# A change to a kernel

A Trainium2 kernel in Tile. Each change is traced through the code before it is run; then its result is given, and at the end why.

## The inputs

From the reference program:

~~~python
D_MODEL = 1024
BATCH = 1
SEQ = 512
DEPTH = 2
D_MIX = 1024
M_HEADS = 4
M_HEAD_DIM = 96
M_WIDTH = M_HEADS * M_HEAD_DIM
M_CHUNK = 128
CONV_WIDTH = 4
A_HEADS = 6
A_NOPE = 64
A_ROPE = 32
A_QK_DIM = A_NOPE + A_ROPE
A_V_DIM = 64
A_WIDTH = A_HEADS * A_V_DIM
A_Q_RANK = 256
A_KV_RANK = 128
ROPE_THETA = 10000.0
Q_BLOCK = 128
C_GROUPS = 4
C_GROUP_DIM = 64
C_WIDTH = C_GROUPS * C_GROUP_DIM
C_CHUNK = 128
IN_SIZES = (M_WIDTH, M_WIDTH, M_WIDTH, M_WIDTH, M_HEADS, M_HEADS,
            A_Q_RANK, A_KV_RANK, A_ROPE, C_WIDTH, C_WIDTH)
D_IN = 4 * M_WIDTH + 2 * M_HEADS + A_Q_RANK + A_KV_RANK + A_ROPE + 2 * C_WIDTH
N_GROUPS = 4
EXPERTS_PER_GROUP = 8
N_EXPERTS = N_GROUPS * EXPERTS_PER_GROUP
TOP_K = 2
D_EXPERT = 256
MOE_BLOCK = 256
EPS = 1e-6
D_MIX_2 = D_MODEL
DN_HEADS = 4
DN_DK = 128
DN_DV = 128
DN_CONV = 4
DN_CHUNK = 64
DN_WIDTH = DN_HEADS * DN_DV
DN_KEY_WIDTH = DN_HEADS * DN_DK
GLA_HEADS = 4
GLA_DK = 64
GLA_DV = 128
GLA_GATE_RANK = 16
GLA_TAU = 16.0
def setup_inputs(seed=0):
    out = dict(first_inputs(seed))
    for name, value in second_inputs(seed + 1).items():
        if name != "x":
            out[name + "_2"] = value
    return out
def setup_inputs(seed=0):
    import zlib
    import numpy as np
    out = dict(_drawn_inputs(seed))
    spreads = {}
    factors = {'m_conv_b': 3.524,
     'a_q_norm': 3.674,
     'a_q_head_norm': 4.794,
     'a_k_head_norm': 3.794,
     'c_v_norm': 7.804,
     'mix_out_norm': 2.816,
     'b_group': 8.0,
     'b_expert': 4.661,
     'gla_gate_b_2': 5.212,
     'dn_norm_g_2': 8.0,
     'gla_norm_g_2': 8.0}
    for name, (base, spread) in spreads.items():
        noise = np.random.default_rng([zlib.crc32(name.encode()), seed]).standard_normal(out[name].shape)
        drawn = base * np.exp(spread * noise) if base else spread * noise
        out[name] = jnp.asarray(drawn.astype(out[name].dtype))
    for name, factor in factors.items():
        out[name] = (out[name] * factor).astype(out[name].dtype)
    return out
~~~

## The kernel

This version passes the check below. Parts that the changes do not touch are left out, as marked.

~~~python
# ... lines 1 to 3 stand in the diff
import concourse.tile as tile
from concourse import mybir
from concourse._compat import with_exitstack
F32 = mybir.dt.float32
F32R = mybir.dt.float32r
BF16 = mybir.dt.bfloat16
I32 = mybir.dt.int32
U8 = mybir.dt.uint8
U32 = mybir.dt.uint32
AF = mybir.ActivationFunctionType
OP = mybir.AluOpType
AX = mybir.AxisListType
PSUM = bass.MemoryType.PSUM
DRAM = bass.MemoryType.DRAM
D = 1024
S = 512
NT = 4
KT = 8
NEG = -1e30
EPS = 1e-6
MH, MD = 4, 96
MW = MH * MD
AH, AQK, AN, AR, AV = 6, 96, 64, 32, 64
AW = AH * AV
# ... lines 28 to 51 stand in the diff
        s += c
        while c:
            o = b % 128
            m = 64 if o % 64 == 0 and c >= 64 else 32
            if o == 0:
                groups.append([])
            groups[-1].append((o, m, p))
            b, c = b + m, c - m
    return [base[p] for p in range(NE)], groups
BASE, GROUPS = _slots()
ALPHA = (2.0 * 2) ** 0.25
def bc(ap, shape):
    return ap.to_broadcast(list(shape))
class Kernel:
    def __init__(self, ctx, tc, a, out, dbg=None):
# ... lines 67 to 69 left out
        self.staged = None
        self.turn = 0
        self.cp = ctx.enter_context(tc.tile_pool(name="const", bufs=1))
        self.ps = ctx.enter_context(tc.tile_pool(name="ps", bufs=1, space=PSUM))
        self.dp = ctx.enter_context(tc.tile_pool(name="dp", bufs=1, space=DRAM))
        self.hp = ctx.enter_context(tc.tile_pool(name="hT", bufs=1))
    def acc(self, p=128, n=512, shape=None, dtype=F32):
        return self.ps.tile(shape or [p, n], dtype, tag="acc", name="acc", bufs=3)
    def mx(self, shape, dtype=F32):
        return self.ps.tile(shape, dtype, tag="mx", name="mx", bufs=5)
    def row_bcast(self, pool, src, n, name, **kw):
        t = pool.tile([128, n], F32, name=name, **kw)
        self.nc.sync.dma_start(out=t, in_=bass.AP(tensor=src.tensor, offset=src.offset, ap=[[0, 128], [1, n]]))
        return t
    def constants_first(self):
        nc, cp = self.nc, self.cp
        self.cos = cp.tile([128, NT, 16], F32, name="cos")
        self.sin = cp.tile([128, NT, 16], F32, name="sin")
        self.ident = cp.tile([128, 128], F32, name="ident")
        self.half = cp.tile([128, 1], F32, name="half")
        self.again = cp.tile([128, 2, KT], F32, name="again")
        with self.tc.tile_pool(name="rope", bufs=1) as tp:
            rows = tp.tile([16, 128], F32, name="arows")
            nc.scalar.dma_start(out=rows, in_=self.a["attn_norm"].rearrange("l (k p) -> (l k) p", p=128))
            self.rope_base(tp)
            ip = tp.tile([128, 128], I32, name="ip")
            nc.gpsimd.iota(ip, pattern=[[1, 128]], base=0, channel_multiplier=-1)
            nc.vector.tensor_scalar(self.ident, ip, 0.0, None, op0=OP.is_equal)
            p = self.mx([128, 16])
            nc.tensor.transpose(p, rows, self.ident[0:16, 0:16])
            nc.vector.tensor_copy(self.again.rearrange("p l k -> p (l k)"), p)
        nc.vector.memset(self.half, -0.5)
    def constants(self):
        nc, cp = self.nc, self.cp
        V = nc.vector
        self.ident_bf = cp.tile([128, 128], BF16, name="ident_bf")
        self.upper = cp.tile([128, 128], F32, name="upper")
        self.supper_bf = cp.tile([128, 128], BF16, name="supper_bf")
        self.ones_bf = cp.tile([128, 128], BF16, name="ones_bf")
        self.ones = cp.tile([128, 128], F32, name="ones")
        self.mask_row = cp.tile([128, 128], BF16, name="mask_row")
# ... lines 111 to 117 stand in the diff
        self.lvl = cp.tile([128, 6, 32], U8, name="lvl")
        self.par = cp.tile([128, 2], F32, name="par")
        self.par8 = cp.tile([128, 2], U8, name="par8")
        with self.tc.tile_pool(name="ctmp", bufs=1) as tp:
            ip = tp.tile([128, 128], I32, name="ip")
            nc.gpsimd.iota(ip, pattern=[[1, 128]], base=0, channel_multiplier=-1)
            V.tensor_scalar(self.upper, ip, 0.0, None, op0=OP.is_ge)
            V.tensor_scalar(self.mask_row, ip, 0.0, NEG, op0=OP.is_gt, op1=OP.mult)
            V.tensor_scalar(self.mask_col, ip, 0.0, NEG, op0=OP.is_lt, op1=OP.mult)
            V.tensor_copy(self.ident_bf, self.ident)
            V.tensor_scalar(self.supper_bf, ip, 0.0, None, op0=OP.is_gt)
            V.memset(self.ones_bf, 1.0)
# ... lines 130 to 137 stand in the diff
            for e in range(NST):
                nc.gpsimd.memset(self.keyc[:, e:e + 1], 65536.0 * (NST - e))
            for p in range(NE):
                b, c = BASE[p]
                nc.gpsimd.memset(self.tab[:, 0, p:p + 1], float(b))
                nc.gpsimd.memset(self.tab[:, 1, p:p + 1], float(c))
            jj = tp.tile([128, 32], I32, name="jj")
            nc.gpsimd.iota(jj, pattern=[[0, 32]], base=0, channel_multiplier=1)
            V.tensor_scalar(jj, jj, 31, None, op0=OP.bitwise_and)
            tt = tp.tile([128, 32], I32, name="tt")
            nc.gpsimd.iota(tt, pattern=[[1, 32]], base=0, channel_multiplier=0)
            xo = tp.tile([128, 32], I32, name="xo")
            V.tensor_tensor(xo, jj, tt, op=OP.bitwise_xor)
            xf = tp.tile([128, 32], F32, name="xf")
            V.tensor_copy(xf, xo)
            up = tp.tile([128, 32], F32, name="up")
            V.tensor_tensor(up, jj, tt, op=OP.is_le)
            V.tensor_scalar(self.par[:, 1:2], jj[:, 0:1], 16.0, None, op0=OP.is_ge)
            V.tensor_scalar(self.par[:, 0:1], jj[:, 0:1], 16.0, None, op0=OP.is_lt)
            V.tensor_copy(self.par8, self.par)
            for i in range(6):
                lo = 0.0 if i == 0 else float(1 << (i - 1))
                hi = 0.0 if i == 0 else float((1 << i) - 1)
                eq = tp.tile([128, 32], F32, name="eq", tag="eq", bufs=2)
                V.tensor_scalar(eq, xf, hi, None, op0=OP.is_le)
                V.scalar_tensor_tensor(eq, xf, lo, eq, op0=OP.is_ge, op1=OP.mult)
                V.tensor_tensor(self.lvl[:, i], eq, up, op=OP.mult)
    def rsqrt(self, pool, src, n, scale, eps, tag):
        nc = self.nc
        if n <= 8:
            t = pool.tile([128, n], F32, name=tag + "_m", tag=tag + "_m")
            nc.vector.tensor_scalar(t, src, scale, eps, op0=OP.mult, op1=OP.add)
# ... lines 170 to 173 left out
        nc.vector.tensor_scalar(v, src, scale, eps, op0=OP.mult, op1=OP.add)
# ... lines 175 to 187 left out
    def transpose_split(self, rows, gain, ks=range(KT)):
        nc = self.nc
        hi, lo = self.split_tiles()
        for k in ks:
            p = self.mx([128, S])
            for t in range(NT):
                nc.tensor.transpose(p[:, t * 128:(t + 1) * 128], rows(t, k), self.ident)
            nc.scalar.activation(hi[:, k], p, AF.Copy, scale=gain(k))
            nc.vector.scalar_tensor_tensor(lo[:, k], p, gain(k), hi[:, k].bitcast(F32), op0=OP.mult, op1=OP.subtract)
        return hi, lo
    def split_tiles(self):
        return [self.hp.tile([128, KT, S], F32R, name="hT" + n, tag="hT" + n, bufs=1) for n in ("_hi", "_lo")]
    def transpose_tile(self, hT, t, rows, diag=None):
# ... lines 201 to 203 left out
        for k in range(0, KT, 4):
            p = self.mx([128, 4, 128])
            for j in range(4):
                r = rows[:, (k + j) * 128:(k + j + 1) * 128]
# ... lines 208 to 211 left out
            nc.scalar.activation(hi[:, k:k + 4, sl], p, AF.Copy)
            nc.vector.tensor_tensor(lo[:, k:k + 4, sl], p, hi[:, k:k + 4, sl].bitcast(F32), op=OP.subtract)
    def stage(self, srcs):
        n = sum(s.shape[1] for s in srcs)
        m = KT if n * KT <= 1024 else 4
        ws = []
        for k in range(0, KT, m):
            w = self.hp.tile([128, m, n], F32, name="st", tag="st", bufs=2)
# ... lines 220 to 224 left out
            ws.append(w)
        return ws
    def load_w(self, srcs, gain=None):
        nc = self.nc
        ws, self.staged = self.staged or self.stage(srcs), None
        m, n = ws[0].shape[1:]
        self.turn = 2 - self.turn
        hi, lo = (self.hp.tile([128, KT, n], F32R, name="w" + nm, tag="w%d" % (self.turn + i), bufs=1)
                  for i, nm in enumerate(("_hi", "_lo")))
        for i, w in enumerate(ws):
            sl = slice(m * i, m * i + m)
            if gain is None:
                nc.scalar.activation(hi[:, sl], w, AF.Copy)
                nc.vector.tensor_tensor(lo[:, sl], w, hi[:, sl].bitcast(F32), op=OP.subtract)
                continue
            for j in range(m):
                k = m * i + j
                nc.scalar.activation(hi[:, k], w[:, j], AF.Copy, scale=gain[:, k:k + 1])
                nc.vector.scalar_tensor_tensor(lo[:, k], w[:, j], gain[:, k:k + 1], hi[:, k].bitcast(F32),
                                               op0=OP.mult, op1=OP.subtract)
        return hi, lo
    def mm3(self, out, lhs, rhs, ks=range(KT)):
# ... lines 247 to 252 left out
    def proj_tok(self, hT, w, t, p, c0=0, c1=None, ks=range(KT)):
# ... lines 254 to 264 left out
    def conv_silu(self, pool, p, m, w, b, out):
        nc = self.nc
        acc = pool.tile([m, S], F32, name="cv_acc", tag="cv_acc", bufs=2)
        if b is None:
            nc.scalar.activation(acc, p, AF.Copy, scale=w(3))
        else:
            nc.scalar.activation(acc, p, AF.Identity, scale=w(3), bias=b)
        for j in range(1, 4):
            nc.vector.scalar_tensor_tensor(acc[:, j:], p[:, :S - j], w(3 - j), acc[:, j:], op0=OP.mult, op1=OP.add)
        th = pool.tile([m, S], F32, name="cv_th", tag="cv_th", bufs=1)
        nc.scalar.activation(th, acc, AF.Tanh)
        nc.vector.scalar_tensor_tensor(out, th, 1.0, acc, op0=OP.add, op1=OP.mult)
    def spill(self, x):
        xd = self.dp.tile([S, D], F32, name="xd", tag="xd", bufs=2)
# ... lines 279 to 285 left out
    def load_x(self, x, src, ts=range(NT)):
        for t in ts:
            self.nc.sync.dma_start(out=x[:, t], in_=src[t * 128:(t + 1) * 128])
    def params(self, tp):
        nc, a, cp = self.nc, self.a, self.cp
        names = (("mix_out_norm", KT), ("a_q_norm", 2), ("a_kv_norm", 1), ("ffn_norm", KT), ("gla_gate_b_2", 2),
                 ("dn_norm_g_2", 1), ("gla_norm_g_2", 1))
        n = 2 * sum(k for _, k in names)
        rows = tp.tile([n, 128], F32, name="prows")
        cols = cp.tile([128, n], F32, name="pcols")
        self.col, i = {}, 0
        for nm, k in names:
            nc.sync.dma_start(out=rows[i:i + 2 * k], in_=a[nm].rearrange("l (k p) -> (l k) p", p=128))
# ... lines 299 to 302 left out
        for src, r in ((a["m_conv_w"].rearrange("l j c -> (l j) c"), 0), (a["m_conv_b"], 8)):
            nc.sync.dma_start(out=mrows[r:r + src.shape[0]], in_=src)
        for i, nm in enumerate(heads):
            nc.sync.dma_start(out=mrows[10 + 2 * i:12 + 2 * i, 0:AQK], in_=a[nm])
        self.gb = cp.tile([128, 2, 8], F32, name="gb")
# ... lines 308 to 310 left out
        nc.tensor.transpose(p, rows, self.ident[0:n, 0:n])
# ... lines 312 to 316 left out
        self.cw = cp.tile([MD, 8, 10], F32, name="cw")
        nc.vector.tensor_scalar(self.cw, p[:, :, 0:10], 0.5, None, op0=OP.mult)
        self.hgc = cp.tile([AQK, 2, 2], F32, name="hgc")
# ... lines 320 to 327 left out
    def mix_layer(self, l, x, xp, xd):
        nc, a, tc = self.nc, self.a, self.tc
        with ExitStack() as st:
# ... lines 331 to 335 left out
            with tc.tile_pool(name=f"hn{l}", bufs=1) as hp:
# ... lines 337 to 344 left out
            if l == 0:
                w0 = self.load_w([w_in[:, 1536:1792]], self.again[:, l])
                self.staged = self.stage([w_in[:, 1792:1960]])
                with tc.tile_pool(name="prm", bufs=1) as tp:
# ... lines 349 to 356 left out
            with ExitStack() as s2:
                lp = s2.enter_context(tc.tile_pool(name=f"ml{l}", bufs=1))
                with ExitStack() as s3:
                    sp = s3.enter_context(tc.tile_pool(name=f"mla{l}", bufs=1))
                    cx = s3.enter_context(tc.tile_pool(name=f"cv{l}", bufs=1))
# ... lines 362 to 365 left out
                    M = self.mlstm_qk(l, mp, lp, cx, hT, w_in)
                with ExitStack() as s3:
                    cp = s3.enter_context(tc.tile_pool(name=f"mlc{l}", bufs=1))
# ... lines 369 to 372 left out
                    sc = self.mlstm_scan(cp, M, y)
# ... lines 374 to 383 left out
            rp = wst.enter_context(tc.tile_pool(name="rt%d" % l, bufs=1, side="right"))
            R = self.router_load(l, rp)
            wp = wst.enter_context(tc.tile_pool(name="wp%d" % l, bufs=1, side="right"))
            rq = st.enter_context(tc.tile_pool(name=f"rq{l}", bufs=1))
# ... lines 388 to 397 left out
            W = {p: self.expert_weights(l, p, wp) for p in range(min(NST, NW - 1))}
# ... lines 399 to 408 left out
    def head_norm(self, pool, src, y, heads, dh, tag, pre=None, gate=None, half=None):
# ... lines 410 to 427 left out
    def gating(self, l, mp, sp, hT, w_in, y):
        nc, a = self.nc, self.a
        ws = sp.tile([128, CG, 128], F32, name="ws")
# ... lines 431 to 527 left out
    def mla_in(self, l, mp, sp, hT, w_in, gt, w0):
# ... lines 529 to 561 left out
        for t in range(NT):
            sl = slice(t * 128, (t + 1) * 128)
            for i in range(2):
# ... lines 565 to 567 left out
                nc.scalar.activation(q[:, t, 3 * i:3 * i + 3].rearrange("p h d -> p (h d)"), p, AF.Copy,
                                     scale=rq[:, t:t + 1])
# ... lines 570 to 695 left out
    def mlstm_scan(self, sp, Mx, y):
# ... lines 697 to 703 left out
        nc.scalar.activation(ab, ab, AF.Exp, scale=-1.0)
# ... lines 705 to 724 left out
        M = sp.tile([4, S], F32, name="Mrow")
        mpv = sp.tile([4, NT + 1], F32, name="mpv")
        nc.vector.memset(mpv, 0.0)
        R = sp.tile([4, 2, S], F32, name="R")
# ... lines 729 to 737 left out
        for c in range(NT):
            nc.vector.scalar_tensor_tensor(bd[:, c], bc(M[:, None, c * 128:(c + 1) * 128], [4, 4, 128]), -1.0,
                                           bc(id4[:, :, None], [4, 4, 128]), op0=OP.mult, op1=OP.mult)
        pr = self.mx([128, 2, NT, 4])
        for i in range(2):
            for c in range(NT):
                nc.tensor.transpose(pr[:, i, c], R[:, i, c * 128:(c + 1) * 128], id4)
        E = sp.tile([128, 2, NT, 4], F32, name="E")
        nc.scalar.activation(E, pr, AF.Exp)
        ar = sp.tile([4, 2, NT], F32, name="ar")
        Ml = M.rearrange("p (c l) -> p c l", c=NT)[:, :, 127]
        nc.vector.tensor_tensor(ar[:, 0], mpv[:, 0:NT], Ml, op=OP.subtract)
# ... lines 750 to 760 left out
        yield
        Ws, Cs = [], [None]
        for c in range(NT):
# ... lines 764 to 767 left out
            W = sp.tile([128, 4, 128], F32, name="W", tag="W", bufs=4)
            for h in range(MH):
                nc.scalar.activation(W[:, h], pd[:, h], AF.Exp, bias=u_col[:, c, h:h + 1])
# ... lines 771 to 773 left out
            nc.vector.scalar_tensor_tensor(W, pS, MD ** -0.5, W, op0=OP.mult, op1=OP.mult)
            Ws.append(W)
            if c < NT - 1:
# ... lines 777 to 780 left out
                nc.scalar.activation(kt, pk, AF.Copy, scale=MD ** -0.5)
# ... lines 782 to 787 left out
                if c == 0:
                    nc.scalar.activation(C, pU, AF.Copy)
# ... lines 790 to 793 left out
                Cs.append(C)
        yield
        for c in range(NT):
# ... lines 797 to 801 left out
            if c:
# ... lines 803 to 805 left out
                for h in range(MH):
                    nc.scalar.activation(num[:, h], pI[:, h], AF.Copy, scale=E[:, 0, c, h:h + 1])
                nc.vector.tensor_tensor(num, pN, num, op=OP.add)
            else:
                nc.scalar.activation(num, pN, AF.Copy)
# ... lines 811 to 813 left out
            nc.vector.tensor_tensor(r, r, E[:, 1, c], op=OP.max)
# ... lines 815 to 820 left out
    def router_load(self, l, rp):
        nc, a = self.nc, self.a
        R = {}
        R["gain"] = gain = rp.tile([128, KT], F32, name="fg")
        nc.gpsimd.dma_start(out=gain, in_=a["ffn_norm"][l].rearrange("(p k) -> p k", k=KT))
        fc = self.col["ffn_norm"][:, l]
        wr = R["wr"] = rp.tile([128, KT, 40], F32, name="wr")
        nc.gpsimd.memset(wr[:, :, 4:8], 0.0)
        nc.gpsimd.dma_start(out=wr[:, :, 0:4], in_=a["w_group"][l].rearrange("(k p) g -> p k g", k=KT),
                            allow_slow_non_contiguous=True)
        nc.gpsimd.dma_start(out=wr[:, :, 8:40], in_=a["w_expert"][l].rearrange("(k p) g -> p k g", k=KT))
        nc.vector.tensor_tensor(wr, wr, bc(fc[:, :, None], [128, KT, 40]), op=OP.mult)
        b = R["b"] = rp.tile([128, 40], F32, name="rb")
        nc.gpsimd.memset(b[:, 4:8], -3e38)
        for src, c, n in ((a["b_group"][l], 0, 4), (a["b_expert"][l], 8, NE)):
            nc.gpsimd.dma_start(out=b[:, c:c + n], in_=bass.AP(tensor=src.tensor, offset=src.offset, ap=[[0, 128], [1, n]]))
# ... lines 837 to 839 left out
        R["E"] = rp.tile([128, 2, NT, NE], BF16, name="E")
        R["Es"] = rp.tile([128, NT, NE], BF16, name="Es")
        R["pc"] = self.mx([128, NE])
        R["pr"] = self.mx([128, NT, NE])
        return R
    def router_tile(self, mp, rp, R, x, t, part):
        nc = self.nc
        V = nc.vector
        ks = range(6) if part == 0 else range(6, KT)
        c0, c1 = 128 * ks[0], 128 * (ks[-1] + 1)
        if part == 0:
            R["xt"] = mp.tile([128, KT, 128], F32, name="rxt", tag="rxt", bufs=2)
            R["ss"] = rp.tile([128, 2], F32, name="rss", tag="rss", bufs=2)
            R["p"] = self.mx([128, 40])
        xt, ss, pl = R["xt"], R["ss"], R["p"]
        for i in range(0, len(ks), 4):
            kk = ks[i:i + 4]
            p = self.mx([128, len(kk), 128])
            for j, k in enumerate(kk):
                nc.tensor.transpose(p[:, j], x[:, t, k * 128:(k + 1) * 128], self.ident)
            if i or part:
                V.tensor_copy(xt[:, kk[0]:kk[-1] + 1], p)
            else:
                nc.scalar.activation(xt[:, kk[0]:kk[-1] + 1], p, AF.Copy)
        sq = mp.tile([128, 768], F32, name="rsq", tag="rsq", bufs=1)
        nc.scalar.activation(sq[:, 0:c1 - c0], x[:, t, c0:c1], AF.Square, accum_out=ss[:, part:part + 1])
        for k in ks:
            nc.tensor.matmul(pl, xt[:, k], R["wr"][:, k], start=(k == 0), stop=(k == KT - 1))
# ... lines 868 to 875 left out
        nc.scalar.activation(R["lg"][:, t], pl, AF.Copy, scale=r)
# ... lines 877 to 883 left out
        V.tensor_scalar(pen, self.iota[:, 0:4], fi[:, 0:1], NEG, op0=OP.not_equal, op1=OP.mult)
# ... lines 885 to 889 left out
        E = R["E"]
        for i in range(2):
            V.tensor_scalar(E[:, i, t], self.iota[:, 0:NE], fi[:, i:i + 1], None, op0=OP.is_equal)
        Es = R["Es"]
        V.tensor_tensor(Es[:, t], E[:, 0, t], E[:, 1, t], op=OP.add)
        for u in range(t):
            nc.tensor.matmul(R["pr"][:, t], self.ones_bf, Es[:, u], start=(u == 0), stop=False)
        nc.tensor.matmul(R["pr"][:, t], self.supper_bf, Es[:, t], start=(t == 0), stop=True)
        nc.tensor.matmul(R["pc"], self.ones_bf, Es[:, t], start=(t == 0), stop=(t == NT - 1))
    def split_rows(self, R, hT, x, t):
        nc = self.nc
        hi, lo = (h[:, :, t * 128:(t + 1) * 128] for h in hT)
        xv = x[:, t].rearrange("p (j k) -> p k j", k=KT)
        r = R["rs"][:, t:t + 1]
        for k in range(0, KT, 4):
            nc.scalar.activation(hi[:, k:k + 4], xv[:, k:k + 4], AF.Copy, scale=r)
            nc.vector.scalar_tensor_tensor(lo[:, k:k + 4], xv[:, k:k + 4], r, hi[:, k:k + 4].bitcast(F32),
                                           op0=OP.mult, op1=OP.subtract)
    def expert_weights(self, l, e, pool=None):
        nc, a = self.nc, self.a
        ws = []
        for i, (nm, k, n) in enumerate((("w1", KT, DE), ("w3", KT, DE), ("w2", 2, D))):
            if pool is None:
                w = self.hp.tile([128, k, n], F32, name=nm, tag="w%d" % i, bufs=1)
            else:
                w = pool.tile([128, k, n], F32, name=nm, tag=nm, bufs=NW - 1)
            if isinstance(e, int):
                nc.sync.dma_start(out=w, in_=a[nm][l, e].rearrange("(p k) f -> p k f", k=k))
            else:
                nc.sync.dma_start(out=w, in_=a[nm][l, bass.ds(e, 1)].rearrange("o (p k) f -> p (o k) f", k=k))
            ws.append(w)
        return ws
    def moe_layer(self, l, x, wp, W, R, hT, nxt=None):
        nc, a, tc = self.nc, self.a, self.tc
        V = nc.vector
        with ExitStack() as st:
            mp = st.enter_context(tc.tile_pool(name=f"moe{l}", bufs=1))
            gain, lg, pen, E, pc, pr = (R[k] for k in ("gain", "lg", "pen", "E", "pc", "pr"))
            hh, hl = hT
            def load(p, e):
# ... lines 930 to 978 stand in the diff
            own = mp.tile([NE, 4], F32, name="own")
            V.scalar_tensor_tensor(scr, key, 1.0, id32, op0=OP.mult, op1=OP.mult, accum_out=own[:, 0:1])
            V.tensor_scalar(scr, key, own[:, 0:1], 0.0, op0=OP.is_gt, op1=OP.add, accum_out=own[:, 1:2])
            poh = mp.tile([NE, NE], F32, name="poh")
            V.tensor_scalar(poh, self.iota[0:NE, 0:NE], own[:, 1:2], None, op0=OP.is_equal)
            order = mp.tile([1, NE + 1], I32, name="order")
            po = self.mx([1, NE])
            nc.tensor.matmul(po, self.pcol[0:NE], poh, start=True, stop=True)
            V.tensor_copy(order[:, 0:NE], po)
# ... lines 988 to 990 left out
            V.reduce_sum(cb, tb, axis=AX.X)
# ... lines 992 to 995 left out
            ov = mp.tile([128, NT, NE], BF16, name="ov")
            slot = mp.tile([128, 2, NT], F32, name="slot")
            V.tensor_tensor(ov, rank, bc(pb[:, 1:2, :], [128, NT, NE]), op=OP.is_ge)
            V.tensor_tensor(v, rank, bc(pb[:, 0:1, :], [128, NT, NE]), op=OP.add)
            V.scalar_tensor_tensor(v, ov, 1e6, v, op0=OP.mult, op1=OP.add)
            for i in range(2):
                sc = mp.tile([128, NT, NE], F32, name="sc", tag="sc", bufs=1)
                V.tensor_tensor(sc, v, E[:, i], op=OP.mult)
                V.reduce_sum(slot[:, i], sc, axis=AX.X)
            V.scalar_tensor_tensor(scr, cnt, 1.0, id32, op0=OP.mult, op1=OP.mult, accum_out=own[:, 2:3])
            V.tensor_tensor(own[:, 3:4], own[:, 2:3], cb[:, 1:2], op=OP.is_gt)
            pm = self.mx([1, 1])
            nc.tensor.matmul(pm, own[:, 3:4], self.ones[0:NE, 0:1], start=True, stop=True)
            V.tensor_copy(order[:, NE:], pm)
            tv = mp.tile([128, NT, 4], F32, name="tv")
            V.tensor_copy(tv[:, :, 0:1], self.tokv)
            V.tensor_copy(tv[:, :, 1], slot[:, 1])
# ... lines 1013 to 1042 stand in the diff
                g = mp.tile([m, 2, 128], F32, name="gg", tag="gg", bufs=1)
                V.scalar_tensor_tensor(g.rearrange("p k j -> p j k"), th.rearrange("p (j k) -> p j k", k=2), 0.5,
                                       ph[:, 1].rearrange("p (j k) -> p j k", k=2), op0=OP.mult, op1=OP.mult)
                return g
            def down(g, segs, m, tok, ws):
                pT = self.mx([128, 2, m])
                for k in range(2):
                    nc.tensor.transpose(pT[:, k], g[:, k], self.ident[0:m, 0:m])
                gT = mp.tile([128, 2, m], F32, name="gT", tag="gT", bufs=1)
                nc.scalar.activation(gT, pT, AF.Copy)
                to = mp.tile([m, 2, 256], F32R, name="to", tag="to", bufs=1)
                for i in range(2):
                    V.tensor_scalar(to[:, i], self.iota[0:m], 256.0 * i, tok, op0=OP.add, op1=OP.is_equal)
                yb = self.hp.tile([m, 2, D], F32R, name="yb", tag="w3", bufs=1)
                for h in range(2):
                    sl = slice(512 * h, 512 * h + 512)
                    py = self.mx([m, 512])
                    for k in range(2):
                        for c, n, w in segs:
                            nc.tensor.matmul(py[c:c + n], gT[:, k, c:c + n], w[2][:, k, sl],
                                             start=(k == 0), stop=(k == 1))
                    nc.scalar.activation(yb[:, 0, sl], py, AF.Copy, scale=ws)
                    V.scalar_tensor_tensor(yb[:, 1, sl], py, ws, yb[:, 0, sl].bitcast(F32), op0=OP.mult, op1=OP.subtract)
                return to.rearrange("p i n -> p (i n)"), yb
            def combine(to, yb):
                for t in range(NT):
                    for h in range(2):
                        sl = slice(512 * h, 512 * h + 512)
                        p = self.acc()
                        for i in range(2):
                            nc.tensor.matmul(p, to[:, t * 128:(t + 1) * 128], yb[:, i, sl], start=(i == 0), stop=(i == 1))
                        V.tensor_tensor(x[:, t, sl], p, x[:, t, sl], op=OP.add)
                        yield
            def loads(segs):
# ... lines 1077 to 1126 stand in the diff
        nc = self.nc
        V = nc.vector
        sh4, sh32 = [128, NT, 4], [128, NT, NE]
        gm = mp.tile([128, NT], F32, name="gm")
        V.reduce_max(gm, lg[:, :, 0:4], axis=AX.X)
        ge = mp.tile(sh4, F32, name="ge")
        V.tensor_tensor(ge, lg[:, :, 0:4], bc(gm[:, :, None], sh4), op=OP.subtract)
        nc.scalar.activation(ge, ge, AF.Exp)
        gs = mp.tile([128, NT], F32, name="gs")
        V.reduce_sum(gs, ge, axis=AX.X)
        V.reciprocal(gs, gs)
        V.scalar_tensor_tensor(ge, pen, 0.0, ge, op0=OP.is_equal, op1=OP.mult)
        gate = mp.tile([128, NT], F32, name="gate")
        V.reduce_sum(gate, ge, axis=AX.X)
        V.tensor_tensor(gate, gate, gs, op=OP.mult)
# ... lines 1142 to 1145 left out
        V.reduce_max(em, le, axis=AX.X)
        V.tensor_tensor(le, le, bc(em[:, :, None], sh32), op=OP.subtract)
        nc.scalar.activation(le, le, AF.Exp)
        for i in range(2):
            t32 = mp.tile(sh32, F32, name="t32", tag="sc", bufs=1)
            V.tensor_tensor(t32, le, E[:, i], op=OP.mult)
            V.reduce_sum(pw[:, i], t32, axis=AX.X)
# ... lines 1153 to 1155 left out
        V.tensor_tensor(pd, pd, gate, op=OP.mult)
        V.tensor_tensor(pw, pw, bc(pd[:, None, :], [128, 2, NT]), op=OP.mult)
    def hybrid_layer(self, l, x, xp, xd):
        nc, a, tc = self.nc, self.a, self.tc
        V = nc.vector
        with ExitStack() as st:
            mp = st.enter_context(tc.tile_pool(name=f"hyb{l}", bufs=1))
# ... lines 1163 to 1174 left out
            sm = mp.tile([24, S], F32, name="sm")
            nc.scalar.activation(sm, p, AF.Copy)
            with ExitStack() as s2:
                dp = s2.enter_context(tc.tile_pool(name=f"dn{l}", bufs=1))
                gp = s2.enter_context(tc.tile_pool(name=f"gla{l}", bufs=1))
                with ExitStack() as s3:
                    lp = s3.enter_context(tc.tile_pool(name=f"gll{l}", bufs=1))
                    G = self.gla_in(l, mp, gp, lp, hT, w_in, sm)
                    cx = s3.enter_context(tc.tile_pool(name=f"cv2{l}", bufs=1))
                    N = self.delta_in(l, mp, dp, cx, hT, w_in, sm)
                    self.gla_levels(lp, gp, G)
                with tc.tile_pool(name=f"dni{l}", bufs=1) as ip:
# ... lines 1187 to 1189 left out
                with tc.tile_pool(name=f"dns{l}", bufs=1) as sp:
# ... lines 1191 to 1203 left out
            with tc.tile_pool(name=f"ln{l}", bufs=1) as lp:
                lg = self.row_bcast(lp, a["ln_g_2"][l], D, "lng")
                lb = self.row_bcast(lp, a["ln_b_2"][l], D, "lnb")
                for c, t, w in self.out_order(a["w_out_2"][l]):
# ... lines 1208 to 1219 left out
                    V.tensor_scalar(x[:, t], x[:, t], mv[:, 0:1], r, op0=OP.subtract, op1=OP.mult)
# ... lines 1221 to 1226 left out
    def silu2(self, pool, p, out, n):
        nc = self.nc
        th = pool.tile([128, n], F32, name="gs_t", tag="gs_t", bufs=2)
        nc.scalar.activation(th, p, AF.Tanh, scale=0.5)
        nc.vector.scalar_tensor_tensor(out, th, 1.0, p, op0=OP.add, op1=OP.mult)
    def gla_in(self, l, mp, op, sp, hT, w_in, sm):
        nc, a = self.nc, self.a
        V = nc.vector
# ... lines 1235 to 1237 left out
        qT = sp.tile([128, 2, S], F32, name="gq")
        kT = sp.tile([128, 2, S], F32, name="gk")
        B = sp.tile([128, 2, S], F32, name="gB")
        lf = sp.tile([128, 2, S], F32, name="glf", tag="ge", bufs=3)
        e = sp.tile([128, 2, S], F32, name="ge", tag="ge", bufs=3)
        for m in range(2):
            p = self.mx([128, S])
# ... lines 1245 to 1247 left out
        nc.scalar.activation(e, e, AF.Exp, scale=-1.0)
        nc.scalar.activation(e, e, AF.Ln, bias=1.0)
        V.scalar_tensor_tensor(lf, lf, 0.0, e, op0=OP.min, op1=OP.subtract)
        for m in range(2):
            for c in range(NT):
                sl = slice(c * 128, (c + 1) * 128)
                V.tensor_tensor_scan(B[:, m, sl], self.ones, lf[:, m, sl], 0.0, op0=OP.mult, op1=OP.add)
        for i, dst in ((1, kT), (0, qT)):
            w = self.load_w([w_in[:, 2056 + 256 * i:2312 + 256 * i]])
            for m in range(2):
                p = self.acc()
                self.proj_feat(hT, w, 128 * m, 128, p)
                nc.scalar.activation(dst[:, m], p, AF.Copy, scale=0.125 if i == 0 else 1.0)
        it = 1.0 / GLA_TAU
        Bl = B.rearrange("p m (c l) -> p (m c) l", l=128)
        eB = op.tile([128, 8], F32, name="geB")
        nc.scalar.activation(eB, Bl[:, :, 127], AF.Exp, scale=it)
        qe = op.tile([128, 2, S], F32, name="gqe")
        nc.scalar.activation(qe, B, AF.Exp, scale=it)
        V.tensor_tensor(qe, qe, qT, op=OP.mult)
        kd = sp.tile([128, 2, S], F32, name="gkd", tag="ge", bufs=3)
        kdv = kd.rearrange("p m (c l) -> p (m c) l", l=128)
        V.tensor_tensor(kdv, bc(Bl[:, :, 127:128], [128, 8, 128]), Bl, op=OP.subtract)
        nc.scalar.activation(kd, kd, AF.Exp, scale=it)
        V.tensor_tensor(kd, kd, kT, op=OP.mult)
        kt = op.tile([128, NT - 1, 2, 128], F32, name="gkt")
        for c in range(NT - 1):
# ... lines 1275 to 1277 left out
            nc.scalar.activation(kt[:, c], p, AF.Copy)
        return dict(qT=qT, kT=kT, B=B, qe=qe, kt=kt, eB=eB)
    def gla_levels(self, sp, op, G):
        nc = self.nc
        V = nc.vector
        qT, kT, B = G["qT"], G["kT"], G["B"]
        it = 1.0 / GLA_TAU
        at = op.tile([128, NT, 4, 128], F32, name="gat")
# ... lines 1286 to 1290 left out
        rows = [slice(0, 64), slice(64, 128)]
        for i in range(8):
# ... lines 1293 to 1295 left out
            else:
                zl = zr = sp.tile([128, 2, S], F32, name="gz", tag="ge", bufs=3)
                Bv = B.rearrange("p m (n u) -> p (m n) u", u=2 * s)
# ... lines 1299 to 1301 left out
                ref = bc(Bv[:, :, s - 1:s], [128, S // s, s])
                V.tensor_tensor(zv[:, :, 0:s], ref, Bv[:, :, 0:s], op=OP.subtract)
                V.tensor_tensor(zv[:, :, s:], Bv[:, :, s:], ref, op=OP.subtract)
                nc.scalar.activation(zl, zl, AF.Exp, scale=it)
# ... lines 1306 to 1309 left out
            for c in range(NT):
                for m in range(2):
                    for g in range(128 // (2 * s) if i > 5 else 4):
                        for r in range(2):
# ... lines 1314 to 1316 left out
                            nc.tensor.matmul(pp[r][o:o + n, c, m], zl[rows[r], m, j0:j0 + n], zr[rows[r], m, t0:t0 + n],
# ... lines 1318 to 1335 left out
        V = nc.vector
# ... lines 1337 to 1352 left out
        V = nc.vector
        qe, kt, eB, at, gv = G["qe"], G["kt"], G["eB"], G["at"], G["gv"]
# ... lines 1355 to 1381 left out
    def delta_in(self, l, mp, dp, cx, hT, w_in, sm):
        nc, a = self.nc, self.a
        V = nc.vector
        cw = dp.tile([128, 12, 4], F32, name="dcw")
        rows = cx.tile([48, 128], F32, name="dcr")
# ... lines 1387 to 1399 left out
        V.tensor_scalar(beta, beta, 0.5, 0.5, op0=OP.mult, op1=OP.add)
# ... lines 1401 to 1407 left out
        nc.scalar.activation(ab, ab, AF.Exp, scale=-1.0)
        nc.scalar.activation(ab, ab, AF.Ln, bias=1.0)
        V.scalar_tensor_tensor(xa, xa, 0.0, ab, op0=OP.max, op1=OP.add)
# ... lines 1411 to 1462 left out
    def delta_prep(self, sp, op, N_):
        nc = self.nc
        V = nc.vector
# ... lines 1466 to 1500 left out
        for j in range(15):
            m, w = 15 - j, j + 1
            tv = tmp[:, 0:m * w].rearrange("p (t n) -> p t n", n=w)
# ... lines 1504 to 1520 left out
    def delta_inverse(self, sp, op, N_):
        nc = self.nc
        V = nc.vector
# ... lines 1524 to 1534 left out
        rows = [slice(32 * b, 32 * b + 32) for b in range(4)]
# ... lines 1536 to 1599 left out
        V = nc.vector
# ... lines 1601 to 1685 left out
    k.staged = k.stage_mix(0)
# ... lines 1687 to 1697 left out
def kernel(**inputs):
# ... lines 1699 to 1710 left out
    for i, (shape, dtype) in enumerate(_OUTS):
        dt = _mybir.dt.from_np(_np.dtype(dtype))
        outs.append(nc.dram_tensor(f"out_{i}_dram", shape, dt, kind="ExternalOutput").ap())
# ... lines 1714 to 1718 left out
~~~

## The check

Each version is built for the chip and then run in the instruction-level simulator with its race detector on. The run must end, and the outputs must be finite and agree with the reference within bounds. A version can fail by a data race, a semaphore race, a deadlock, NaN or inf, wrong values, a read of memory that it has not written, or a refusal by the build. The simulator fills memory that was never written with NaN and refuses most reads of bytes that still belong to an earlier tile. Tile gives a tile its slot at its first write; tiles of one tag take their slots in the order in which the code first writes them, while other ready work may be reordered; a deadlock over slots is found when the kernel is built.

## Change 1, to the kernel above

~~~diff
--- before.py
+++ after.py
@@ -1,3 +1,4 @@
+import itertools
 import math
 from contextlib import ExitStack
 import concourse.bass as bass
@@ -28,24 +29,21 @@
 CG, CD = 4, 64
 NE, DE = 32, 256
 GLA_TAU = 16.0
-NST = 3
+NST = 1
 NW = 5
 BIG, MID, SMALL = 96, 64, 32
-NBIG, NMID = 4, 10
+TURNS = "S BS BS BS BS MSS MSS MSS MSS MSS MSS MM MM"
 WIN = 64
 def _slots():
-    big, mid, small = (list(range(i, j)) for i, j in ((NST, NST + NBIG), (NST + NBIG, NST + NBIG + NMID),
-                                                      (NST + NBIG + NMID, NE)))
-    size = [BIG] * (NST + NBIG) + [MID] * NMID + [SMALL] * len(small)
-    seq, s = list(range(NST)), NST * BIG
-    while big:
-        q = small if s % 128 == 96 else big
-        seq.append(q.pop(0))
-        s += size[seq[-1]]
-    while s % 64:
-        seq.append(small.pop(0))
-        s += SMALL
-    seq += mid + small
+    turns = TURNS.replace(" ", "")
+    size, free, p = [BIG] * NST, {}, NST
+    for kind, n in (("B", BIG), ("M", MID), ("S", SMALL)):
+        c = turns.count(kind)
+        free[kind] = list(range(p, p + c))
+        size += [n] * c
+        p += c
+    assert p == NE and sum(size) % 128 == 0
+    seq = list(range(NST)) + [free[kind].pop(0) for kind in turns]
     base, groups, s = {}, [], 0
     for p in seq:
         b, c = base[p] = s, size[p]
@@ -111,7 +109,6 @@
         self.mask_col = cp.tile([128, 128], BF16, name="mask_col")
         self.iota = cp.tile([128, 256], F32, name="iota")
         self.tokv = cp.tile([128, NT, 1], F32, name="tokv")
-        self.sbase = cp.tile([128, NST], F32, name="sbase")
         self.pcol = cp.tile([128, 1], F32, name="pcol")
         self.keyc = cp.tile([128, NE], F32, name="keyc")
         self.tab = cp.tile([NE, 2, NE], F32, name="tab")
@@ -130,8 +127,6 @@
             V.memset(self.ones, 1.0)
             nc.gpsimd.iota(self.iota, pattern=[[1, 256]], base=0, channel_multiplier=0, allow_small_or_imprecise_dtypes=True)
             nc.gpsimd.iota(self.pcol, pattern=[[0, 1]], base=0, channel_multiplier=1, allow_small_or_imprecise_dtypes=True)
-            nc.gpsimd.iota(self.sbase, pattern=[[BIG, NST]], base=-1000000, channel_multiplier=0,
-                           allow_small_or_imprecise_dtypes=True)
             nc.gpsimd.iota(self.tokv, pattern=[[128, NT], [0, 1]], base=0, channel_multiplier=1,
                            allow_small_or_imprecise_dtypes=True)
             V.tensor_scalar(self.keyc, self.iota[:, 0:NE], -1.0, float(NE - 1), op0=OP.mult, op1=OP.add)
@@ -930,49 +925,33 @@
                 W[p] = self.expert_weights(l, e, None if len(W) % NW == NW - 1 else wp)
             for p in range(NW - 1, NST):
                 load(p, p)
-            es4 = [128, 2, NT, NST]
-            far = mp.tile([128, NT, NST], F32, name="far")
-            V.tensor_scalar(far, pr[:, :, 0:NST], float(BIG), 1e6, op0=OP.is_ge, op1=OP.mult)
-            vs = mp.tile([128, NT, NST], F32, name="vs")
-            V.tensor_tensor(vs, pr[:, :, 0:NST], bc(self.sbase[:, None, :], [128, NT, NST]), op=OP.add)
-            V.tensor_tensor(vs, vs, far, op=OP.add)
-            es = mp.tile(es4, F32, name="es")
-            V.tensor_tensor(es, E[:, :, :, 0:NST], bc(vs[:, None], es4), op=OP.mult)
-            slot0 = mp.tile([128, 2, NT], F32, name="slot0")
-            V.reduce_sum(slot0, es, axis=AX.X)
             def one_hot(src, base, n):
                 sl = mp.tile([128, 2, NT], F32, name="sl", tag="sl", bufs=2)
                 V.tensor_scalar(sl, src, base, None, op0=OP.subtract)
-                oh = mp.tile([128, NT, n], F32R, name="oh", tag="oh", bufs=1)
+                oh = mp.tile([128, NT, n], F32R, name="oh", tag="oh", bufs=2)
                 for t in range(NT):
                     o2 = mp.tile([128, n], F32, name="oh2", tag="oh2", bufs=1)
                     V.tensor_scalar(o2, self.iota[:, 0:n], sl[:, 1, t:t + 1], None, op0=OP.is_equal)
                     V.scalar_tensor_tensor(oh[:, t], self.iota[:, 0:n], sl[:, 0, t:t + 1], o2, op0=OP.is_equal, op1=OP.add)
                 return oh
             def gather(oh, n, tag="st"):
-                xt = []
+                xt = self.hp.tile([128, KT, n], F32, name="xt", tag=tag, bufs=2 if tag == "st" else 1)
                 for k in range(KT):
-                    if k == len(xt):
-                        m = min(KT, 1024 // n)
-                        xh = self.hp.tile([128, m, n], F32, name="xt", tag=tag, bufs=2 if tag == "st" else 1)
-                        xt += [xh[:, j] for j in range(m)]
                     p = self.acc(n=n)
                     for t in range(NT):
                         ts = slice(t * 128, (t + 1) * 128)
                         nc.tensor.matmul(p, hh[:, k, ts], oh[:, t], start=(t == 0), stop=False)
                         nc.tensor.matmul(p, hl[:, k, ts], oh[:, t], start=False, stop=(t == NT - 1))
                     if k % 2:
-                        nc.scalar.activation(xt[k], p, AF.Copy, scale=gain[:, k:k + 1])
+                        nc.scalar.activation(xt[:, k], p, AF.Copy, scale=gain[:, k:k + 1])
                     else:
-                        V.tensor_scalar(xt[k], p, gain[:, k:k + 1], None, op0=OP.mult)
-                return xt
+                        V.tensor_scalar(xt[:, k], p, gain[:, k:k + 1], None, op0=OP.mult)
+                    yield xt
             rank = mp.tile([128, NT, NE], F32, name="rank")
-            oh = one_hot(slot0, -1e6, 256)
             nc.scalar.activation(rank, pr, AF.Copy)
             id32 = self.ident[0:NE, 0:NE]
             cnt = mp.tile([NE, NE], F32, name="cnt")
             V.tensor_copy(cnt, pc[0:NE])
-            xt = gather(oh, 256)
             key = mp.tile([NE, NE], F32, name="key")
             V.scalar_tensor_tensor(key, cnt, 32.0, self.keyc[0:NE], op0=OP.mult, op1=OP.add)
             scr = mp.tile([NE, NE], F32, name="scr")
@@ -1013,30 +992,32 @@
             pw = mp.tile([128, 2, NT], F32, name="pw")
             self.gate_weights(mp, lg, pen, E, pw)
             V.tensor_copy(tv[:, :, 2:4], pw.rearrange("p i t -> p t i"))
-            def table(oh, base, s0, m):
+            def table(oh, base, m):
                 p = self.mx([m, 4])
                 for t in range(NT):
-                    nc.tensor.matmul(p, oh[:, t, s0:s0 + m].bitcast(F32), tv[:, t], start=(t == 0), stop=(t == NT - 1))
+                    nc.tensor.matmul(p, oh[:, t].bitcast(F32), tv[:, t], start=(t == 0), stop=(t == NT - 1))
                 f = mp.tile([m, 4], F32, name="tf", tag="tf", bufs=3)
                 V.tensor_copy(f, p)
                 c = mp.tile([m, 2], F32, name="tc", tag="tc", bufs=2)
-                V.tensor_scalar(c[:, 0:1], f[:, 1:2], base, float(s0), op0=OP.subtract, op1=OP.subtract)
-                V.tensor_scalar(c[:, 0:1], c[:, 0:1], self.pcol[0:m], None, op0=OP.is_equal)
+                V.tensor_scalar(c[:, 0:1], f[:, 1:2], base if isinstance(base, float) else base[0:m], self.pcol[0:m],
+                                op0=OP.subtract, op1=OP.is_equal)
                 ws = mp.tile([m, 1], F32, name="ws", tag="ws", bufs=3)
                 V.tensor_scalar(c[:, 1:2], c[:, 0:1], -1.0, 1.0, op0=OP.mult, op1=OP.add)
                 V.tensor_tensor(c[:, 1:2], c[:, 1:2], f[:, 2:3], op=OP.mult)
                 V.scalar_tensor_tensor(ws, c[:, 0:1], f[:, 3:4], c[:, 1:2], op0=OP.mult, op1=OP.add)
                 return f, ws
-            def up(xt, s0, segs, m, fill=()):
+            def rows(src, base, n, tag="st", fill=()):
                 fill = iter(fill)
+                oh = one_hot(src, base, n)
+                for xt in gather(oh, n, tag):
+                    next(fill, None)
+                return (xt, *table(oh, base, n))
+            def up(xt, segs, m):
                 ph = self.acc(p=m, shape=[m, 2, DE])
                 for i in range(2):
                     for k in range(KT):
                         for c, n, w in segs:
-                            nc.tensor.matmul(ph[c:c + n, i], xt[k][:, s0 + c:s0 + c + n], w[i][:, k],
-                                             start=(k == 0), stop=(k == KT - 1))
-                        if k % 2:
-                            next(fill, None)
+                            nc.tensor.matmul(ph[c:c + n, i], xt[:, k, c:c + n], w[i][:, k], start=(k == 0), stop=(k == KT - 1))
                 th = mp.tile([m, DE], F32, name="th", tag="th", bufs=1)
                 nc.scalar.activation(th, ph[:, 0], AF.Tanh, scale=0.5)
                 V.scalar_tensor_tensor(th, th, 1.0, ph[:, 0], op0=OP.add, op1=OP.mult)
@@ -1077,50 +1058,47 @@
                 for c, m, p in segs:
                     if p not in W:
                         load(p, nc.sync.value_load(order[0:1, p:p + 1], min_val=0, max_val=NE - 1))
-            last, done = len(GROUPS) - 1, None
-            for g0 in range(0, len(GROUPS), 2):
-                gs_ = GROUPS[g0:g0 + 2]
-                n = 128 * len(gs_)
-                if g0:
-                    oh = one_hot(slot, float(g0 * 128), n)
-                for segs in gs_:
-                    loads(segs)
-                if g0:
-                    xt = gather(oh, n)
-                for i, segs in enumerate(gs_):
-                    f, ws = table(oh, float(g0 * 128), i * 128, 128)
-                    if g0 + i == last:
-                        list(combine(*done))
-                        break
-                    segs = [(c, m, W[p]) for c, m, p in segs]
-                    g = up(xt, i * 128, segs, 128, combine(*done) if done else ())
-                    done = down(g, segs, 128, f[:, 0:1], ws)
-            many = nc.values_load(order[0:1, NE:NE + 1], min_val=0, max_val=NE)
-            with tc.If(many > 0):
-                code = mp.tile([128, 2, NT], F32, name="code")
-                V.scalar_tensor_tensor(v, bc(self.iota[:, None, 0:NE], [128, NT, NE]), float(S), rank, op0=OP.mult, op1=OP.add)
-                V.scalar_tensor_tensor(v, v, 1.0, ov, op0=OP.add, op1=OP.mult)
-                for i in range(2):
-                    sc = mp.tile([128, NT, NE], F32, name="sc", tag="sc", bufs=1)
-                    V.tensor_tensor(sc, v, E[:, i], op=OP.mult)
-                    V.reduce_sum(code[:, i], sc, axis=AX.X)
-                V.tensor_scalar(code, code, -1.0, None, op0=OP.add)
-                base = mp.tile([128, 1], F32, name="base")
-                V.memset(base, 0.0)
-                with tc.For_i(0, NE, 1) as e:
-                    w = self.expert_weights(l, e, wp)
-                    with tc.For_i(0, S // WIN, 1):
-                        oh = one_hot(code, base, WIN)
-                        xo = gather(oh, WIN, "w3")
-                        V.tensor_tensor(tv[:, :, 1], code[:, 1], bc(base, [128, NT]), op=OP.subtract)
-                        fo, wo = table(oh, 0.0, 0, WIN)
-                        sg = [(0, WIN, w)]
-                        list(combine(*down(up(xo, 0, sg, WIN), sg, WIN, fo[:, 0:1], wo)))
-                        V.tensor_scalar(base, base, float(WIN), None, op0=OP.add)
+            def more():
+                many = nc.values_load(order[0:1, NE:NE + 1], min_val=0, max_val=NE)
+                with tc.If(many > 0):
+                    code = mp.tile([128, 2, NT], F32, name="code")
+                    V.scalar_tensor_tensor(v, bc(self.iota[:, None, 0:NE], [128, NT, NE]), float(S), rank, op0=OP.mult, op1=OP.add)
+                    V.scalar_tensor_tensor(v, v, 1.0, ov, op0=OP.add, op1=OP.mult)
+                    for i in range(2):
+                        sc = mp.tile([128, NT, NE], F32, name="sc", tag="sc", bufs=1)
+                        V.tensor_tensor(sc, v, E[:, i], op=OP.mult)
+                        V.reduce_sum(code[:, i], sc, axis=AX.X)
+                    V.tensor_scalar(code, code, -1.0, None, op0=OP.add)
+                    base = mp.tile([128, 1], F32, name="base")
+                    V.memset(base, 0.0)
+                    with tc.For_i(0, NE, 1) as e:
+                        w = self.expert_weights(l, e, wp)
+                        with tc.For_i(0, S // WIN, 1):
+                            V.tensor_copy(tv[:, :, 1], code[:, 1])
+                            xo, fo, wo = rows(code, base, WIN, "w3")
+                            sg = [(0, WIN, w)]
+                            list(combine(*down(up(xo, sg, WIN), sg, WIN, fo[:, 0:1], wo)))
+                            V.tensor_scalar(base, base, float(WIN), None, op0=OP.add)
+            segments = lambda g: [(c, m, W[p]) for c, m, p in GROUPS[g]]
+            done, n = None, len(GROUPS)
+            nx = rows(slot, 0.0, 128)
+            for g in range(n):
+                if g < n - 1:
+                    loads(GROUPS[g])
+                fill = combine(*done) if done else iter(())
+                if g == n - 2:
+                    loads(GROUPS[n - 1])
+                    list(fill)
+                    more()
+                xt, f, ws = nx
+                if g < n - 1:
+                    nx = rows(slot, 128.0 * (g + 1), 128, fill=itertools.islice(fill, 6))
+                h = up(xt, segments(g), 128)
+                list(fill)
+                done = down(h, segments(g), 128, f[:, 0:1], ws)
             if nxt:
                 self.staged = nxt()
-            segs = [(c, m, W[p]) for c, m, p in GROUPS[last]]
-            list(combine(*down(up(xt, n - 128, segs, 128), segs, 128, f[:, 0:1], ws)))
+            list(combine(*done))
             if "xm%d" % l in self.dbg:
                 nc.sync.dma_start(out=self.dbg["xm%d" % l].rearrange("(t p) d -> p t d", p=128), in_=x)
     def gate_weights(self, mp, lg, pen, E, pw):
~~~

### Trace

1. The hunks, in order:
   - `import itertools`.
   - `NST` goes 3 to 1, and `_slots` is driven by `TURNS`.
   - The `sbase` tile and its iota go.
   - `far`, `vs`, `es`, `slot0` go, with the early `one_hot(slot0, ...)` and `gather(oh, 256)`.
   - Tag `oh` goes to bufs=2, and `gather` becomes a generator over one `[128, KT, n]` tile (tag `st` or `w3`).
   - `table` loses `s0` and takes `base` as float or AP. `rows` is new, and `up` loses `s0` and `fill`.
   - The group loop handles 128 slots per turn, with `nx` one group ahead. The overflow block becomes `more()`, called at `g == n - 2`.

2. `_slots`. Letters in `TURNS`: S = 1+4+12 = 17, B = 4, M = 6+4 = 10. `p` ends at 1+4+10+17 = 32 = NE. Sizes sum to 96 + 384 + 640 + 544 = 1664 = 13*128, so both halves of the assert hold. Group 0 is (0,64,p0), (64,32,p0), (96,32,p15). Groups 1 to 4 have the same B,S form, 5 to 10 are 64+32+32, and 11 and 12 are 64+64. Every group starts at `o == 0`, and every segment start is a multiple of 32 and its width 32 or 64, so output partitions fall on the tile positions the Trainium skill lists in "TensorE: Matmul & The Clock Gate".

3. Who serves expert 0 without `slot0`? `keyc[:, 0]` is 65536, above any other key (at most 512*32+31 = 16415), so expert 0 has position 0 and base 0. `slot` is summed over all 32 experts from `rank` plus `pb`, so it covers expert 0. `rows(slot, 0.0, 128)` comes after `slot`, `tv` and `pw` are written. The removed names have no reader in the printed lines.

4. Weights. `W` starts as {0}. Load index i takes the `hp` set when i % 5 == 4, otherwise one of 4 in `wp`. Group 0 brings the count to 2, group 4 to 10 and group 10 to 28. Groups 11 and 12 are indices 28 to 31, with 29 in `hp` and 28, 30, 31 in `wp`. Does `more()` still find a `wp` slot? Both last groups are loaded and unused, so 3 of 4 are held. Indices 25 to 27 belong to group 10, whose `down` is already coded, so the fourth slot goes to `w = self.expert_weights(l, e, wp)`. In the middle, group 6 (indices 13 to 15) waits only on indices 8 to 10, used in groups 3, 4 and 5. No cycle.

5. Other tags.
   - `st`, bufs 2: xt of g and g+1 are live, and g-1 ended with `up(g-1)`. `nxt()` stages only after the last `up`.
   - `w3`, bufs 1: yb of g-1 is finished by `list(fill)` before `down(g)` writes. At g = 11 `list(fill)` stands before `more()`. Inside it xo is read by `up` before `down` writes yb.
   - `tf` and `ws`, bufs 3: two are live, plus none of g-1. In `more()` there is group 11's plus its own.
   - `to`, bufs 1: read by `combine`, finished by `list(fill)`.
   - `oh`: 2*[4*128*4] = 4096 bytes, equal to the former single 4096. `oh2` shrinks.

6. Generators. `rows` takes one item per k over 8 k; `islice(fill, 6)` yields 6 and then stops without drawing a seventh. `list(fill)` takes the other 2, 8 in all = NT*2. At g = 0 `fill` is empty. At g = 11 it is already drained, so the islice is empty. At g = 12 `list(fill)` runs all 8 of group 11, and the closing `list(combine(*done))` takes group 12. Each group is added once.

7. PSUM. `gather`, `combine` and `up` each use `acc` (3 banks) and evacuate before the next step relies on it; `table` and `down` use `mx`. `pr` and `pc` are last read by `rank` and `cnt`, earlier than any new `mx` pressure. In `up`, start for i = 1 clears bits over columns of i = 0, whose sums are complete by then. No open group is broken.

8. Operands in `table`. `V.tensor_scalar(c[:, 0:1], f[:, 1:2], base..., self.pcol[0:m], ...)` has an immediate or a `[m,1]` F32 pointer, and a second F32 pointer. The Trainium skill, page "VectorE: DVE Perf Modes", asks only that two `[P, 1]` scalars share a dtype; both are F32. The result is (f1 - base) == partition, the same integer test as before. `base` is an int-valued tile written by `V.memset` before the loops.

9. `tv[:, :, 1]` and `more()`. It is written as `slot[:, 1]` before the loop. In `more()`, `V.tensor_copy(tv[:, :, 1], code[:, 1])` replaces it and nothing restores it. Does any `table` with slot values come later? At g = 11 the order is `more()`, then `nx = rows(slot, 1536.0, 128, ...)`, whose `table` reads `tv[:, t]`. So if `many > 0`, group 12 reads code: an example row with slot1 = 1540 should give 4 == 4 and weight f[3]. With code -1 it gives -1537 == 4, false, and weight f[2]. Second-choice rows of positions 13 and 14 then get the first-choice weight. Formerly the last `table` ran before the If. This is a true fault of order, conditional on overflow.

10. Is `many > 0` on the checked inputs? It needs a count above its position's capacity: expert 0 above 96, the four largest others above 96, the next ten above 64, or any of the last 17 above 32. The 1024 assignments average 32 per expert. Formerly three experts were fixed at 96, with 4, 10 and 15 dynamic ones; now one is fixed, with 4, 10 and 17. The 32-row class is thus entered at the same dynamic rank, taken over 31 experts and not 29, so only a little tighter. The raised `b_group` and `b_expert` skew the counts by an amount their undisplayed draws decide. The counts cannot be formed from the printed lines. The overflow path is 32*8 = 256 loop trips per layer, and the class sizes read as fitted to keep it untaken.

11. If `many` is 0, the copy into `tv` never runs: the write stands inside `tc.If(many > 0)`. Group 12's `table` then sees slot values and the result equals the reference.

12. Weighing. No space, slot, bank or operand fault was found. The one real defect is the overwrite of `tv[:, :, 1]` ahead of group 12's table, giving wrong finite values only when an expert overflows. The riskiest access is that read in `rows(slot, 1536.0, ...)`, closed by the If not being taken. The capacities look chosen for these inputs, so the forecast is a pass, with wrong values as the main alternative.

Verdict before the run: it passes the check (chance of passing: 66 in 100).

### Result

The version passed the check.

## Why change 1 passed

A near version deadlocked:

~~~text
DeadlockException: Deadlock detected!
Tile w_hi_6808 (needed by I-6810, InstActivation from kernel.py::236) is waiting for a slot of tag 'w0' of pool 'hT' (bufs=1); all of that tag's slots are held by w1_6177.
Tile xt_6506 (needed by I-6516, InstTensorScalarPtr from kernel.py::951) is waiting for a slot of tag 'st' of pool 'hT' (bufs=2); all of that tag's slots are held by st_6487, st_6489.
Tile acc_6537 (needed by I-6538, InstMatmult from kernel.py::946) is waiting for a slot of tag 'acc' (without tag= or offset=, a tile's tag is its name) of pool 'ps' (bufs=3); all of that tag's slots are held by acc_6507, acc_6517, acc_6527.
[cut]
~~~

From that version to this one (the hunks that bear on the fault; 5 others are left out):

~~~diff
--- before.py
+++ after.py
@@ -934,11 +935,7 @@
                     V.scalar_tensor_tensor(oh[:, t], self.iota[:, 0:n], sl[:, 0, t:t + 1], o2, op0=OP.is_equal, op1=OP.add)
                 return oh
-            def gather(oh, n):
-                xt = []
+            def gather(oh, n, tag="st"):
+                xt = self.hp.tile([128, KT, n], F32, name="xt", tag=tag, bufs=2 if tag == "st" else 1)
                 for k in range(KT):
-                    if k == len(xt):
-                        m = min(KT, 1024 // n)
-                        xh = self.hp.tile([128, m, n], F32, name="xt", tag="st", bufs=2)
-                        xt += [xh[:, j] for j in range(m)]
                     p = self.acc(n=n)
                     for t in range(NT):
@@ -1076,30 +1075,28 @@
                         w = self.expert_weights(l, e, wp)
                         with tc.For_i(0, S // WIN, 1):
-                            oh = one_hot(code, base, WIN)
-                            xo = gather(oh, WIN)
-                            V.tensor_tensor(tv[:, :, 1], code[:, 1], bc(base, [128, NT]), op=OP.subtract)
-                            fo, wo = table(oh, 0.0, 0, WIN)
+                            V.tensor_copy(tv[:, :, 1], code[:, 1])
+                            xo, fo, wo = rows(code, base, WIN, "w3")
                             sg = [(0, WIN, w)]
-                            list(combine(*down(up(xo, 0, sg, WIN), sg, WIN, fo[:, 0:1], wo)))
+                            list(combine(*down(up(xo, sg, WIN), sg, WIN, fo[:, 0:1], wo)))
                             V.tensor_scalar(base, base, float(WIN), None, op0=OP.add)
-            done = None
-            i = len(GROUPS) % 2
-            for g0, g1 in [(0, i)] * i + [(j, j + 2) for j in range(i, len(GROUPS), 2)]:
-                for segs in GROUPS[g0:g1]:
-                    loads(segs)
-                if g1 == len(GROUPS):
-                    list(combine(*done))
-                    done = None
+            segments = lambda g: [(c, m, W[p]) for c, m, p in GROUPS[g]]
+            done, n = None, len(GROUPS)
+            nx = rows(slot, 0.0, 128)
+            for g in range(n):
+                if g < n - 1:
+                    loads(GROUPS[g])
+                fill = combine(*done) if done else iter(())
+                if g == n - 2:
+                    loads(GROUPS[n - 1])
+                    list(fill)
                     more()
-                    if nxt:
-                        self.staged = nxt()
-                oh = one_hot(slot, float(g0 * 128), 128 * (g1 - g0))
-                xt = gather(oh, 128 * (g1 - g0))
-                for g in range(g0, g1):
-                    s0 = 128 * (g - g0)
-                    f, ws = table(oh, float(g0 * 128), s0, 128)
-                    segs = [(c, m, W[p]) for c, m, p in GROUPS[g]]
-                    h = up(xt, s0, segs, 128, combine(*done) if done else ())
-                    done = down(h, segs, 128, f[:, 0:1], ws)
+                xt, f, ws = nx
+                if g < n - 1:
+                    nx = rows(slot, 128.0 * (g + 1), 128, fill=itertools.islice(fill, 6))
+                h = up(xt, segments(g), 128)
+                list(fill)
+                done = down(h, segments(g), 128, f[:, 0:1], ws)
+            if nxt:
+                self.staged = nxt()
             list(combine(*done))
             if "xm%d" % l in self.dbg:
~~~

The easiest place to break is the two-slot tag `st`, shared by the `xt` of `gather` and by the `st` tiles of `stage`.

In the near version, `self.staged = nxt()` stands inside `if g1 == len(GROUPS)`, before the last `xt = gather(...)`. The message shows both slots held by st_6487 and st_6489 while xt_6506 waits. Those tiles are released only after `load_w` reads them. Its w_hi_6808 waits for tag `w0`, held by w1_6177, likely an expert weight that a last `up` must read, and that `up` needs `xt`. The three held `acc` tiles are likely gather sums that cannot be copied into `xt`.

Here `nxt()` follows the group loop. All `up` calls are then coded, so both `xt` slots and the last expert weights can be released without `load_w`. Within the loop, only the `xt` of g and g+1 are live; that of g-1 ended with `up(g-1)`. The overflow path takes tag `w3`.

The deciding rule comes from the check's text: tiles of one tag take slots in the order in which the code first writes them. The kernel before the change also calls `nxt()` early, but after its last `gather` had written `xt`. Tile refused the near version while building, so nothing reached a chip.

The trace in hindsight. The forecast was right. Step 5 decided it: "`nxt()` stages only after the last `up`"; step 12 nevertheless ranked another access as riskiest.

Step 4 is false in "used in groups 3, 4 and 5": indices 8 and 9 belong to group 4 and 10 to group 5; group 3 has 6 and 7. No cycle follows. Step 3's "at most 512*32+31 = 16415" is loose: `keyc` for expert 1 is 30, so 16414.

Step 9's overwrite of `tv[:, :, 1]` before group 12's table stands in the passing version, and in the near one's last turn. It needs `many > 0`. The pass does not show whether that branch ran; such a case is not run as far as printed. Step 10's "read as fitted" is a guess; the counts are not printed.

To carry over. When a prefetch into a shared tag moves relative to the loop that fills the same tag, check that the prefetch's consumer can run without any tile of that tag that is first written after the prefetch. When a conditional block moves ahead of a reader, check which shared tiles it rewrites.
